# A change to a kernel

A Trainium2 kernel in raw Bass. Each change is traced through the code before it is run; then its result is given, and at the end why.

## The inputs

From the reference program:

~~~python
D_MODEL = 1024
BATCH = 1
SEQ = 256
DEPTH = 2
D_FF = 2816
N_EVEN = (DEPTH + 1) // 2
N_ODD = DEPTH // 2
N_ADA = 9
EPS = 1e-6
NEG_INF = -1e30
Q_BLOCK = 128
CONV_WIDTH = 512
CONV_GROUPS = 8
CONV_TAPS = 3
MLA_HEADS = 8
MLA_NOPE = 64
MLA_ROPE = 32
MLA_V = 64
Q_LORA = 256
KV_LORA = 128
ROPE_THETA = 10000.0
HY_IN = 3 * CONV_WIDTH + Q_LORA + KV_LORA + MLA_ROPE
HY_MIX = CONV_WIDTH + MLA_HEADS * MLA_V
NSA_HEADS = 16
NSA_KV_HEADS = 2
NSA_GROUP = NSA_HEADS // NSA_KV_HEADS
NSA_DK = 64
CMP_BLOCK = 32
CMP_STRIDE = 16
CMP_HID = 128
SLC_BLOCK = 64
N_SEL = 8
WINDOW = 512
FORCE_SCORE = 1e4
NSA_KV_W = 2 * NSA_KV_HEADS * NSA_DK
NSA_IN = NSA_HEADS * NSA_DK + 3 * NSA_KV_W + 3 * NSA_HEADS
N_MIXERS = 2
CONV_WIDTH_2 = 31
N_HEADS = 8
HEAD_DIM = 64
QK_WIDTH = N_HEADS * 2 * HEAD_DIM
V_WIDTH = N_HEADS * 2 * HEAD_DIM
RMS_EPS = 1e-6
SUBLN_EPS = 1e-5
LN_EPS = 1e-5
N_CONV_LAYERS = (DEPTH + 1) // 2
N_ATTN_LAYERS = DEPTH // 2
_drawn_inputs = setup_inputs
def setup_inputs(seed=0):
    out = dict(first_inputs(seed))
    for name, value in second_inputs(seed + 1).items():
        if name != "x":
            out[name + "_2"] = value
    return out
def setup_inputs(seed=0):
    import zlib
    import numpy as np
    out = dict(_drawn_inputs(seed))
    spreads = {}
    factors = {'norm_g': 3.615,
     'hy_q_norm': 8.0,
     'hy_kv_norm': 8.0,
     'nsa_cmp_pe': 21.264,
     'nsa_gate_b': 23.262,
     'attn_lambda_q1_2': 6.694,
     'attn_lambda_q2_2': 3.944,
     'conv_b_pw1_2': 2.667,
     'conv_ln_b_2': 2.809}
    for name, (base, spread) in spreads.items():
        noise = np.random.default_rng([zlib.crc32(name.encode()), seed]).standard_normal(out[name].shape)
        drawn = base * np.exp(spread * noise) if base else spread * noise
        out[name] = __import__('jax').numpy.asarray(drawn.astype(out[name].dtype))
    for name, factor in factors.items():
        out[name] = (out[name] * factor).astype(out[name].dtype)
    return out
~~~

## The kernel

This version passes the check below. Parts that the changes do not touch are left out, as marked.

~~~python
import math
from contextlib import ExitStack
from itertools import groupby
import numpy as np
import concourse.bass as bass
from concourse import mybir
F32 = mybir.dt.float32
F32R = mybir.dt.float32r
BF16 = mybir.dt.bfloat16
I32 = mybir.dt.int32
ALU = mybir.AluOpType
ACT = mybir.ActivationFunctionType
AXX = mybir.AxisListType.X
P = 128
# ... lines 15 to 17 left out
KD = D // P
FF = 2816
STEP = 2 * P
NSTEP = FF // STEP
SLAB = 2048
# ... lines 23 to 25 left out
PAIR = 4
NPAIR = 2 * NADA * KD // PAIR
# ... lines 28 to 30 left out
A, B = 0, 1
# ... lines 32 to 65 left out
class Count(dict):
    def take(self, name, n=1):
        v = self.get(name, 0)
        self[name] = v + n
        return v
def program(nc, x_in, pos_in, vec_in, con_in, ada_in, stream_in, out):
    ctx = ExitStack()
    with ctx:
        def sb(name, shape, dt=F32):
            return ctx.enter_context(nc.sbuf_tensor(name, shape, dt))
        def ps(name, shape):
            return ctx.enter_context(nc.psum_tensor(name, shape, F32))
        def sem(name):
            return ctx.enter_context(nc.semaphore(name))
# ... lines 80 to 83 left out
        ada_acc = sb("ada_acc", [P, PAIR * P])
# ... lines 85 to 92 left out
        z_hi = sb("z_hi", [P, 2 * T], F32R)
        z_lo = sb("z_lo", [P, 2 * T], F32R)
# ... lines 95 to 107 left out
        ones = {n: sb(f"ones{n}", [P, P]) for n in (1024, 256, 128)}
        one = sb("one", [P, 2])
        ident_b = sb("ident_b", [P, P], BF16)
        causal_b = sb("causal_b", [P, P], BF16)
        dist_b = sb("dist_b", [P, TT, T], BF16)
# ... lines 113 to 118 stand in the diff
        qT = sb("qT", [P, KD, T])
        kT = sb("kT", [P, KD, T])
        vt = sb("vt", [P, TT, D])
        ot = sb("ot", [P, TT, D])
        pr = sb("pr", [P, 3, 2 * T])
# ... lines 124 to 131 left out
        Y = ps("Y", [P, KD, T])
        AB = ps("AB", [P, 2, 512])
        M = ps("M", [P, 512])
# ... lines 135 to 144 left out
        ada_mac = sem("ada_mac")
        ada_cols = sem("ada_cols")
# ... lines 147 to 151 left out
        const_ready = sem("const_ready")
# ... lines 153 to 190 left out
        pt_ready = sem("pt_ready")
        pv_done = sem("pv_done")
        o_read = sem("o_read")
        sqrt_ready = sem("sqrt_ready")
        yg_ready = sem("yg_ready")
# ... lines 196 to 201 stand in the diff
        head_root = sem("head_root")
        nsa_ot = sem("nsa_ot")
        turned = sem("turned")
        cmp_copied = sem("cmp_copied")
        blk_ready = sem("blk_ready")
# ... lines 207 to 247 left out
        NSLAB = sum({"ffn": 3 * NSTEP, "hybrid": 14, "nsa": 16, "conformer": 12, "diff": 16}.get(kind, 0)
                    for kind, *_ in plan)
# ... lines 250 to 257 left out
        ADA_FFN = {0: (4, 10), 1: (16, 10), 2: (26, 8), 3: (34, 2)}
        ADA_MIX = (14, 15)
        ADA_BEGIN = 4
        ADA_PE = 2
        WIDE = P
# ... lines 263 to 356 left out
        y_tok = by_token(Y[:, 0:2 * TT, :].rearrange("p (t s) n -> p t (s n)", t=TT))
        ab_tok = by_token(AB[:, :, :])
        def tok(t_):
            return t_[:, :].rearrange("p (t n) -> p t n", t=TT)
        def result_bank(eng, c, n, b):
            last = c["slab"] - c["ahead"] - 1
# ... lines 363 to 367 left out
            else:
                eng.wait_ge(used[last % 3], last // 3 + 1)
        @block.sync
        def _(sp):
# ... lines 372 to 389 left out
            def load_ada(buf, q, done):
                if done is not None:
                    sp.wait_ge(ada_mac, done)
                sp.dma_start(ada_raw[:, buf, :], ada_in[bass.ds(q, 1), :, :].rearrange("a p n -> (a p) n")
                             ).then_inc(ada_in_[buf], 16)
            def begin():
# ... lines 396 to 404 left out
                sp.wait_ge(ada_mac, KD)
# ... lines 406 to 410 left out
            def ffn(f):
                q0, n_ada = ADA_FFN.get(f, (0, 0))
# ... lines 413 to 418 left out
                j0 = c.take("slab", 3 * NSTEP - 3) - 1
                (sa, na), (sb_, nb), (sw, nw) = step_slots(j0)
                def step(i, ada, a):
                    load_unit(sb_, i * 3 + (j0 - 3), 1, i + nb)
                    load(sw, i * 3 + (j0 - 1), i + nw)
                    if ada:
                        load_ada(0, i + (q0 - 1), i * KD + KD * (q0 - 1 - ADA_PE))
                    if a:
                        load_unit(sa, i * 3 + j0, 0, i + (na + 1))
                for flags, run in groupby(range(1, NSTEP), lambda i: (i <= n_ada, i < NSTEP - 1)):
                    run = list(run)
                    with sp.Fori(run[0], run[-1] + 1) as i:
                        step(i, *flags)
# ... lines 432 to 438 left out
            def hybrid():
# ... lines 440 to 445 left out
                load_ada(0, ADA_MIX[0], KD * (ADA_MIX[0] - ADA_PE))
                some(HY_SLABS[3:9])
                load_ada(0, ADA_MIX[1], KD * (ADA_MIX[1] - ADA_PE))
# ... lines 449 to 461 left out
        def _(pe):
# ... lines 463 to 466 left out
                return hi[j % 3], lo[j % 3], used[j % 3]
            def cols(q):
                pe.wait_ge(ada_mac, q * KD + KD * (1 - ADA_PE))
                for j in range(PAIR):
# ... lines 471 to 476 stand in the diff
            def begin():
                def acc_cols(q, n, acc):
                    pe.wait_ge(ada_mac, n * KD)
                    for j in range(PAIR):
                        mm = nc.tensor.matmul(first_bank(q)[:, j * WIDE:(j + 1) * WIDE], acc[:, j * P:(j + 1) * P],
                                              one[:, 0:1].to_broadcast([P, WIDE]), start=True, stop=True)
                    mm.then_inc(ada_first, 1)
                def matvec(q, buf):
                    w = ada_chunks(buf)
                    for j in range(PAIR):
                        for k in range(KD):
                            mm = nc.tensor.matmul(first_bank(q)[:, j * WIDE:(j + 1) * WIDE],
                                                  w[k][:, j * P:(j + 1) * P], cact[:, k:k + 1].to_broadcast([P, WIDE]),
                                                  start=(k == 0), stop=(k == KD - 1))
                    mm.then_inc(ada_first, 1)
                pe.wait_ge(const_ready, 1)
# ... lines 493 to 497 left out
                acc_cols(0, 1, ada_acc)
# ... lines 499 to 503 left out
                for j in range(PAIR):
                    for k in range(KD // 2):
                        nc.tensor.matmul(first_bank(3)[:, j * WIDE:(j + 1) * WIDE], w[k][:, j * P:(j + 1) * P],
                                         cact[:, k:k + 1].to_broadcast([P, WIDE]), start=(j == 0 and k == 0), stop=False,
# ... lines 508 to 510 left out
                for j in range(PAIR):
                    mm = nc.tensor.matmul(first_bank(3)[:, j * WIDE:(j + 1) * WIDE], ada_acc[:, j * P:(j + 1) * P],
                                          one[:, 0:1].to_broadcast([P, WIDE]), start=False, stop=True,
                                          skip_group_check=True)
                mm.then_inc(ada_first, 1)
            def sums(parts, ones_):
                for i, (done, n, sq) in enumerate(parts):
                    pe.wait_ge(done, n)
                    for t in range(TT):
                        mm = nc.tensor.matmul(M[:, t * WIDE:(t + 1) * WIDE], sq[:, t * P:(t + 1) * P], ones_[:, 0:WIDE],
# ... lines 521 to 523 left out
            def spread(fill=None):
# ... lines 525 to 527 left out
                for t in range(TT):
                    mm = nc.tensor.matmul(N[:, t * P:(t + 1) * P], root[:, t:t + 1].to_broadcast([P, P]),
# ... lines 530 to 569 left out
            def first_up():
                c.take("half")
                js = [c.take("slab") for _ in range(2)]
                for part, j in enumerate(js):
                    pe.wait_ge(lo_done[j % 3], j // 3 + 1)
                    w_hi, w_lo = unit(j % 3)
                    for kk in range(KD // 2):
                        k = part * KD // 2 + kk
                        if k:
                            wait_h(k)
                            for t in range(TT):
                                mm = mm3_tok(y_tok[:, t], k, t, w_hi[:, kk], w_lo[:, kk], False, k == KD - 1)
                            continue
                        pe.wait_ge(hh_ready, c["h"] - KD + 1)
                        for t in range(TT):
                            for w in (w_hi, w_lo):
                                nc.tensor.matmul(y_tok[:, t], h_hi[:, 0, t * P:(t + 1) * P], w[:, 0], start=w is w_hi,
                                                 stop=False)
                        wait_h(0)
                        for t in range(TT):
                            nc.tensor.matmul(y_tok[:, t], h_lo[:, 0, t * P:(t + 1) * P], w_hi[:, 0], start=False,
                                             stop=False)
                    mm.then_inc(used[j % 3], 1)
            def turn_gated(done):
                pe.wait_ge(gf_done, done)
                for t in range(TT):
                    for cc in range(2):
                        mm = nc.tensor.transpose(N[:, cc * T + t * P:cc * T + (t + 1) * P],
                                                 gf[:, t * T + cc * P:t * T + (cc + 1) * P], ident[:, :])
                mm.then_inc(g_turned, 1)
            def by_chunk(banks):
                js = [c.take("slab") for _ in banks]
                half = c.take("half") + 1
                pe.wait_ge(hh_ready, c["h"] - KD + 1)
                for i, (j, bank) in enumerate(zip(js, banks)):
# ... lines 605 to 615 left out
                for k in range(1, KD):
                    wait_h(k)
                    for i, (j, bank) in enumerate(zip(js, banks)):
# ... lines 619 to 628 left out
            def down(slot, t_hi=g_hi, t_lo=g_lo, first=False, last=False, between=None):
                for n in range(KD):
                    if n == KD // 2 and between:
                        between()
                    for cc in range(2):
                        at = cc * D + n * P
                        mm = mm3(Y[:, n, :], hi[slot][:, at:at + P], lo[slot][:, at:at + P],
                                 t_hi[:, cc * T:(cc + 1) * T], t_lo[:, cc * T:(cc + 1) * T],
                                 first and n % 2 == 0 and cc == 0, False, skip_group_check=True)
                    if last and n % 2 and n < KD - 1:
# ... lines 639 to 645 stand in the diff
                    sums([(acc_ready, f - 3, rstd)], ones[1024])
                    c.take("stat")
                ring = step_slots(c.take("slab", 3 * NSTEP - 3))
                def step(i, ada, first=False, last=False):
                    pe.wait_ge(lo_done[ring[0][0]], i + (ring[0][1] + 1))
                    up(ring[0][0], 0)
                    if first:
                        turn_gated(i + g0)
                    pe.wait_ge(lo_done[ring[1][0]], i + (ring[1][1] + 1))
                    up(ring[1][0], 1)
                    pe.wait_ge(lo_done[ring[2][0]], i + (ring[2][1] + 1))
# ... lines 657 to 663 stand in the diff
                for ada, run in groupby(range(2, NSTEP - 1), lambda i: i <= n_ada):
                    run = list(run)
                    with pe.Fori(run[0], run[-1] + 1) as i:
                        step(i, ada)
                step(NSTEP - 1, NSTEP - 1 <= n_ada, last=True)
                j = c.take("slab")
                pe.wait_ge(lo_done[j % 3], j // 3 + 1)
                pe.wait_ge(glo_done, g0 + NSTEP)
                down(j % 3, z_hi, z_lo, last=True)
# ... lines 673 to 692 left out
            def features(outs, paced=False):
                w_hi, w_lo, done = slab()
# ... lines 695 to 701 left out
                return mm.then_inc(done, 1)
            def tokens(outs, n):
                w_hi, w_lo, done = slab()
# ... lines 705 to 709 left out
                return mm.then_inc(done, 1)
# ... lines 711 to 714 left out
            def out_product_of(h0):
                parts_of = {}
                def part(j, chunks):
                    if chunks[0] == 0:
                        parts_of[j] = slab()
                    w_hi, w_lo, done = parts_of[j]
# ... lines 721 to 726 left out
                    if chunks[-1] == KD - 1:
                        mm.then_inc(done, 1)
# ... lines 729 to 739 left out
            def attention(groups, lead, beside=None):
                g0 = c.take("grp", len(groups))
# ... lines 742 to 787 left out
                def values(g):
                    G, gr = g0 + g, groups[g]
                    pe.wait_ge(pt_ready, G + 1)
                    if "values" in gr:
                        done, count = values_read[gr["values"]]
                        pe.wait_ge(done, count)
# ... lines 794 to 814 left out
            def hybrid():
                held = {}
                def half(cc, outs=None):
                    if cc == 0:
                        held["slab"], held["outs"] = slab(), halves(outs if outs is not None else result(held["reader"]))
                    w_hi, w_lo, done = held["slab"]
# ... lines 821 to 824 left out
                    if cc == 1:
                        mm.then_inc(done, 1)
# ... lines 827 to 846 left out
                w_hi, w_lo, done = slab()
                pe.wait_ge(read_act, c["read_a"])
                pe.wait_ge(lat_ready, 1)
                for h in range(0, 8, 2):
# ... lines 851 to 856 left out
                    mm.then_inc(res_ready if h < 6 else done, 1)
# ... lines 858 to 860 left out
                w_hi, w_lo, done = slab()
# ... lines 862 to 868 left out
                for i in range(4):
# ... lines 870 to 876 left out
                    mm.then_inc(res_ready if i < 3 else done, 1)
# ... lines 878 to 882 left out
                def piece(reader, cc):
                    def run():
# ... lines 885 to 889 left out
                def out_part(j, chunks):
                    if chunks[0] == 0:
                        held["out", j] = slab()
                    w_hi, w_lo, done = held["out", j]
# ... lines 894 to 905 left out
                    if chunks[-1] == KD - 1:
                        mm.then_inc(done, 1)
# ... lines 908 to 927 left out
            def nsa():
                by_chunk([y_bank(0), y_bank(1)])
                features(halves(result("a")))
                def parts(w, outs, which):
                    w_hi, w_lo, done = w
                    for i in which:
# ... lines 934 to 937 left out
                        if i == 2 * KD - 1:
                            mm.then_inc(done, 1)
                def compressed(kv, between):
                    w_hi, w_lo, done = held["c"] if kv else slab()
# ... lines 942 to 944 left out
                    for j in range(16):
# ... lines 946 to 948 left out
                        if j == 15:
                            mm.then_inc(done, 1)
# ... lines 951 to 954 left out
                def gate_part(k):
                    if k == 0:
                        held["g"] = slab()
                    w_hi, w_lo, done = held["g"]
# ... lines 959 to 961 left out
                    if k == KD - 1:
                        mm.then_inc(done, 1)
# ... lines 964 to 973 left out
                def token_part(i):
                    if i == 0:
                        held["v"], held["vouts"] = slab(), halves(result("d"))
                    w_hi, w_lo, done = held["v"]
# ... lines 978 to 981 left out
                    if i == 2 * KD - 1:
                        mm.then_inc(done, 1)
# ... lines 984 to 1023 left out
                part = out_product_of(c["h"])
# ... lines 1025 to 1058 left out
            def diff():
# ... lines 1060 to 1068 left out
                def feature_half(cc):
                    if cc == 0:
                        held["slab"], held["outs"] = slab(), halves(result("a"))
                    w_hi, w_lo, done = held["slab"]
# ... lines 1073 to 1076 left out
                    if cc == 1:
                        mm.then_inc(done, 1)
                def token_half(t):
                    if t == 0:
                        held["slab"], held["outs"] = slab(), halves(result("a"))
                    w_hi, w_lo, done = held["slab"]
# ... lines 1083 to 1086 left out
                    if t == 1:
                        mm.then_inc(done, 1)
# ... lines 1089 to 1101 left out
                def keys_then_values(pair):
                    def run():
# ... lines 1104 to 1107 left out
                def values(pair):
                    def run():
# ... lines 1110 to 1114 left out
                part = out_product_of(c["h"])
# ... lines 1116 to 1131 left out
        def _(pool):
# ... lines 1133 to 1151 left out
        def _(act):
# ... lines 1153 to 1157 left out
            def split(slot, n):
# ... lines 1159 to 1161 left out
                nc.scalar.activation(hi[slot][:, :], raw[slot][:, :], ACT.Copy).then_inc(hi_done[slot], 1)
            def next_slab():
                if c.get("ahead", 0):
# ... lines 1165 to 1168 left out
            def ahead(n=2):
                n = min(n, NSLAB - c.get("slab", 0))
                for _ in range(n):
                    next_slab()
                c["ahead"] = n
            def begin():
                act.wait_ge(vec_loaded, 16)
                nc.scalar.activation(cact[:, :], v("c", 0, 8), ACT.Silu).then_inc(act_ready, 1)
                act.wait_ge(const_ready, 1)
                sqrt_table()
                act.wait_ge(x_loaded, 16)
                act.wait_ge(const_ready, 2)
# ... lines 1181 to 1183 left out
            def deviation(eps=eps_):
                act.wait_ge(stat_ready, c.take("stat") + 1)
                nc.scalar.activation(root[:, :], M[:, 0:TT * WIDE:WIDE], ACT.Sqrt, bias=eps[:, 0:1]).then_inc(sqrt_ready, 1)
            def sqrt_table():
                nc.scalar.activation(eps_[:, 1:2], eps_[:, 0:1], ACT.Sqrt)
            def squares():
                for k in range(KD):
                    if c.get("x_new"):
# ... lines 1192 to 1197 left out
            def norm(n):
                c.take("hh", KD)
                if n in DEFERRED:
                    g = pre_gain(n)
                    for k in range(KD):
                        act.wait_ge(x_new, c["x_new"] - KD + k + 1)
                        nc.scalar.activation(h_hi[:, k, :], x[:, k, :], ACT.Copy, scale=g[:, k:k + 1]
# ... lines 1205 to 1211 left out
                for k in range(KD):
# ... lines 1213 to 1215 left out
                                             bias=modv(n // 3, 3 * (n % 3), k)).then_inc(hh_ready, 1)
                    else:
                        nc.scalar.activation(h_hi[:, k, :], hf[:, k, :], ACT.Copy).then_inc(hh_ready, 1)
            def g_split(g, to=g_hi):
# ... lines 1220 to 1225 stand in the diff
                next_slab()
                if f == 0:
                    rope_tables()
                j0 = c.take("slab", 3 * NSTEP - 4) - 1
                (sa, na), (sb_, nb), (sw, nw) = step_slots(j0)
                def silu_of(a, slot, n):
                    act.wait_ge(used[slot], n)
                    if f >= 4:
                        for t in range(TT):
                            ins = nc.scalar.activation(silu[:, t * T:(t + 1) * T], a[:, t], ACT.Silu,
                                                       scale=root[:, t:t + 1])
# ... lines 1237 to 1243 stand in the diff
                    silu_of(a_, slot_b, n_b)
                    if not (first and f >= 4):
                        split(sb_, i + nb)
                    split(sw, i + nw)
# ... lines 1248 to 1257 stand in the diff
                g_split(g0 + NSTEP - 1, z_hi)
                if f >= 4:
                    c.take("stat")
                sqrt_table()
                ahead()
            def add(n):
                c.take("x_new", KD)
                if n >= 6:
                    last = c["slab"] - c["ahead"] - 1
                    for b in range(KD // 2):
                        if n % 3 == 1:
# ... lines 1269 to 1274 left out
                            j = last - 3 + b
# ... lines 1276 to 1283 left out
                    else:
                        act.wait_ge(gate_set, c.take("gate_set") + 1)
                        for k in (KD - 2, KD - 1):
                            nc.scalar.activation(hf[:, k, :], Y[:, k, :], ACT.Copy, scale=gate[:, k:k + 1]
# ... lines 1288 to 1311 left out
            def attention(groups, lead, beside=None, evict=None):
                g0 = c.take("grp", len(groups))
# ... lines 1314 to 1342 left out
                for g in range(len(groups) - lead - 2, len(groups)):
                    if evict and (g == len(groups) - 1 or groups[g + 1]["batch"] != groups[g]["batch"]):
                        act.wait_ge(pv_done, g0 + g + 1)
# ... lines 1346 to 1355 left out
            def hybrid():
# ... lines 1357 to 1387 left out
                nc.scalar.activation(z_hi[:, 0:T], hf[:, 3, :], ACT.Copy).then_inc(lat_hi, 1)
# ... lines 1389 to 1427 left out
            def nsa():
# ... lines 1429 to 1442 left out
                for kv in range(2):
                    act.wait_ge(blk_ready, kv + 1)
                    nc.scalar.activation((g_hi, z_hi)[kv][:, 0:32 * NCMP], blocks[kv], ACT.Copy).then_inc(cmp_hi, 1)
# ... lines 1446 to 1458 left out
                nc.scalar.activation(hid[:, :], M[:, 0:2 * NCMP], ACT.Silu).then_inc(hid_ready, 1)
                ready(5)
                nc.scalar.activation(gate_rows, y_bank(2)[0:48, 0:T], ACT.Copy).then_inc(gate_copied, 1)
# ... lines 1462 to 1495 left out
            def conformer():
# ... lines 1497 to 1523 left out
                for k in range(KD + 1):
# ... lines 1525 to 1527 left out
                    if k:
                        act.wait_ge(ln_silu, k)
                        nc.scalar.activation(h_hi[:, k - 1, :], kT[:, k - 1, :], ACT.Copy).then_inc(hh_ready, 1)
# ... lines 1531 to 1591 left out
        def _(dve):
# ... lines 1593 to 1597 left out
            def split(slot, n):
                dve.wait_ge(hi_done[slot], n + 1)
                nc.vector.tensor_tensor(lo[slot][:, :], raw[slot][:, :], hi[slot][:, :].bitcast(F32),
                                        ALU.subtract).then_inc(lo_done[slot], 1)
            def next_slab():
                if c.get("ahead", 0):
# ... lines 1604 to 1607 left out
            def ahead(n=2):
                n = min(n, NSLAB - c.get("slab", 0))
                for _ in range(n):
                    next_slab()
                c["ahead"] = n
            def low_part(j, part):
                slot, at = j % 3, slice(part * SLAB // 2, (part + 1) * SLAB // 2)
                dve.wait_ge(hi_done[slot], j // 3 + 1)
                nc.vector.tensor_tensor(lo[slot][:, at], raw[slot][:, at], hi[slot][:, at].bitcast(F32), ALU.subtract
                                        ).then_inc(lo_done[slot] if part else lo_half, 1)
# ... lines 1618 to 1620 left out
            def mac(buf, q, n, acc=ada_acc):
                dve.wait_ge(ada_in_[buf], n * 16 + 16)
                w = ada_chunks(buf)
                nc.vector.tensor_scalar(acc[:, :], w[0], cact[:, 0:1], None, ALU.mult).then_inc(ada_mac, 1)
                for k in range(1, KD):
                    dve.wait_ge(ada_mac, q * KD + (k - ADA_PE * KD))
                    nc.vector.scalar_tensor_tensor(acc[:, :], w[k], cact[:, k:k + 1], acc[:, :],
                                                   ALU.mult, ALU.add).then_inc(ada_mac, 1)
            def first_mod(q, n):
                dve.wait_ge(ada_first, n)
                nc.vector.tensor_tensor(mod[:, q * PAIR:(q + 1) * PAIR], first_bank(q)[:, 0:PAIR * WIDE:WIDE],
                                        v("ada_b", q * PAIR, PAIR), ALU.add).then_inc(ada_mod, 1)
            def mod_out(q):
                dve.wait_ge(ada_cols, q + (1 - ADA_BEGIN))
                at = q * PAIR
                b = vec[:, bass.ds(at + VEC["ada_b"][0], PAIR)]
                nc.vector.tensor_tensor(mod[:, bass.ds(at, PAIR)], M[:, 0:PAIR * WIDE:WIDE], b, ALU.add).then_inc(ada_mod, 1)
            def begin():
                nc.vector.memset(one[:, :], 1.0)
                nc.vector.memset(eps_[:, :], EPS)
                nc.vector.memset(ln_eps[:, :], 1e-5)
                for n, t in ones.items():
                    nc.vector.memset(t[:, :], 1.0 / n)
# ... lines 1644 to 1649 stand in the diff
                con = hf[:, :, :].rearrange("p k t -> p (k t)")
                nc.vector.tensor_copy(ident[:, :], con[:, 0:P])
                nc.vector.tensor_copy(ident_b[:, :], con[:, 0:P])
                nc.vector.tensor_copy(causal_b[:, :], con[:, CON["causal"]:CON["causal"] + P])
                nc.vector.tensor_copy(dist_b[:, :, :].rearrange("p a b -> p (a b)"),
                                      con[:, CON["dist"]:CON["dist"] + TT * T])
                nc.vector.tensor_copy(cmp_b[:, :, :].rearrange("p a b -> p (a b)"),
                                      con[:, CON["cmp"]:CON["cmp"] + TT * NCMP])
                for h in range(8):
                    nc.vector.tensor_scalar(slope_b[:, h, :], con[:, 0:P], -SLOPES[h], None, ALU.mult)
                nc.vector.tensor_copy(small[:, 0:4], con[:, CON["row_ok"]:CON["row_ok"] + 4]
                                      ).then_inc(const_ready, 1)
                mac(1, ADA_PE + 1, 0, gf)
                root_of_sqrt()
                first_mod(1, 1)
                first_mod(0, 2)
                first_mod(2, 3)
                next_slab()
                dve.wait_ge(ada_late[1], 16)
                w = ada_chunks(0)
                for k in range(KD // 2, KD):
                    if k == KD // 2:
                        ins = nc.vector.tensor_scalar(ada_acc[:, :], w[k], cact[:, k:k + 1], None, ALU.mult)
                    else:
                        dve.wait_ge(ada_part, k - KD // 2)
                        ins = nc.vector.scalar_tensor_tensor(ada_acc[:, :], w[k], cact[:, k:k + 1], ada_acc[:, :],
# ... lines 1676 to 1680 left out
                dve.wait_ge(rstd_ready, c["stat"] - c.get("unspread", 0))
                c["ada0"] = 1
            def rope_angles():
# ... lines 1684 to 1689 left out
                dve.wait_ge(const_ready, 2)
# ... lines 1691 to 1700 left out
            def rsqrt(y, value, t, done=None):
                link(nc.vector.tensor_scalar(y.bitcast(I32), value.bitcast(I32), -0.5, float(0x5f3759df),
                                             ALU.mult, ALU.add))
                for step in range(3):
                    link(nc.vector.tensor_tensor(t, value, y, ALU.mult))
                    link(nc.vector.scalar_tensor_tensor(t, t, -0.5, y, ALU.mult, ALU.mult))
                    last = nc.vector.scalar_tensor_tensor(y, t, 1.5, y, ALU.add, ALU.mult)
                    if step == 2 and done is not None:
                        last.then_inc(done, 1)
                    else:
                        link(last)
            def root_of(eps, scale=None):
                dve.wait_ge(stat_ready, c.take("stat") + 1)
                vh, tmp = var[:, 0:TT], var[:, TT:2 * TT]
                link(nc.vector.tensor_scalar(vh, M[:, 0:TT * WIDE:WIDE], eps, -0.5, ALU.add, ALU.mult))
                link(nc.vector.tensor_scalar(root[:, :].bitcast(I32), vh.bitcast(I32), -0.5, RSQRT_SEED,
                                             ALU.mult, ALU.add))
                for step in range(3):
# ... lines 1719 to 1723 left out
                    last = step == 2 and scale is None
                    for t in range(TT):
                        y = root[:, t:t + 1]
                        dve.wait_ge(dve_link, at + t + 1)
                        nc.vector.scalar_tensor_tensor(y, tmp[:, t:t + 1], 1.5, y, ALU.add, ALU.mult
                                                       ).then_inc(root_ready if last else dve_link, 1)
# ... lines 1730 to 1735 left out
            def root_of_sqrt(eps=EPS):
# ... lines 1737 to 1739 left out
                nc.vector.tensor_scalar(vh, M[:, 0:TT * WIDE:WIDE], eps, -0.5, ALU.add, ALU.mult).then_inc(dve_link, 1)
# ... lines 1741 to 1752 left out
            def rstd_of(eps, scale=None, copy=True):
                root_of(eps, scale)
                dve.wait_ge(rstd_ready, c["stat"] - c.get("unspread", 0))
                if copy:
                    link(nc.vector.tensor_copy(rstd[:, :], N[:, 0:T]))
            def low_half(n, k):
                dve.wait_ge(hh_ready, c["hh"] + k + 1)
                nc.vector.scalar_tensor_tensor(h_lo[:, k, :], x[:, k, :], pre_gain(n)[:, k:k + 1],
                                               h_hi[:, k, :].bitcast(F32), ALU.mult, ALU.subtract).then_inc(h_ready, 1)
# ... lines 1762 to 1766 left out
            def norm(n):
# ... lines 1768 to 1782 left out
                if n:
                    root_of_sqrt()
                    dve.wait_ge(rstd_ready, c["stat"] - c.get("unspread", 0))
# ... lines 1786 to 1788 left out
                for k in range(KD + 1):
# ... lines 1790 to 1794 left out
                    if k:
                        j = k - 1
                        dve.wait_ge(hh_ready, hh0 + k)
                        if n < 6:
                            ins = nc.vector.scalar_tensor_tensor(
                                h_lo[:, j, :], hf[:, j, :], modv(n // 3, 3 * (n % 3), j),
                                h_hi[:, j, :].bitcast(F32), ALU.add, ALU.subtract)
                        else:
                            ins = nc.vector.tensor_tensor(h_lo[:, j, :], hf[:, j, :], h_hi[:, j, :].bitcast(F32),
                                                          ALU.subtract)
# ... lines 1805 to 1816 left out
                ins.then_inc(gf_done, 1)
            def gate_lo(g, to_hi=g_hi, to_lo=g_lo):
                dve.wait_ge(ghi_done, g + 1)
                nc.vector.tensor_tensor(to_lo[:, :], N[:, :], to_hi[:, :].bitcast(F32), ALU.subtract
                                        ).then_inc(glo_done, 1)
# ... lines 1822 to 1827 stand in the diff
                next_slab()
                if f >= 4:
                    root_of(EPS)
                    c.take("unspread")
                j0 = c.take("slab", 3 * NSTEP - 4) - 1
                (sa, na), (sb_, nb), (sw, nw) = step_slots(j0)
# ... lines 1834 to 1836 left out
                def step(i, b, out_, mac_, a, first=False):
                    if first and f >= 4:
                        split(sb_, i + nb)
                    gated(i + (g0 - 1), b)
                    if not (first and f >= 4):
                        split(sb_, i + nb)
                    split(sw, i + nw)
                    gate_lo(i + (g0 - 1))
                    if out_:
                        mod_out(i + (q0 - 2))
                    if mac_:
# ... lines 1848 to 1853 stand in the diff
                    with dve.Fori(run[0], run[-1] + 1) as i:
                        step(i, ab_tok[:, :, B], *flags)
                next_slab()
                gated(g0 + NSTEP - 1, ab_tok[:, :, B])
                gate_lo(g0 + NSTEP - 1, z_hi, z_lo)
                if n_ada == NSTEP - 1:
                    c["last_mod"] = q0 + NSTEP - 2
                if n_ada:
                    c["mod"] = q0 + n_ada
            def add(n):
                c.take("x_new", KD)
                half = 0.5 if n % 3 != 1 else 1.0
                j0 = c["slab"]
                n_ahead = min(2, NSLAB - j0)
                yg0 = (n - 6) * KD - 2 * c.get("by_act", 0)
                def gates_():
                    if n < 6:
                        if c.get("last_mod"):
# ... lines 1872 to 1885 left out
                def first_low():
                    if n_ahead:
                        split(j0 % 3, j0 // 3)
                def second_low():
                    if n_ahead:
                        low_part(j0 + 1, 0)
                        c["half_of"] = j0 + 1
# ... lines 1893 to 1931 left out
                dve.wait_ge(rstd_ready, c["stat"] - c.get("unspread", 0))
# ... lines 1933 to 1951 left out
            def final():
                c.take("x_new", KD)
                root_of_sqrt()
                dve.wait_ge(rstd_ready, c["stat"] - c.get("unspread", 0))
# ... lines 1956 to 1985 left out
            def attention(groups, lead, batch, beside=None):
                n = len(groups)
                g0 = c.take("grp", n)
                b0 = c.take("batch", groups[-1]["batch"] + 1)
                for s_ in range(n + lead + 2):
# ... lines 1991 to 2011 left out
                    if s_ >= lead + 2:
                        g = s_ - lead - 2
                        if g == n - 1 or groups[g + 1]["batch"] != groups[g]["batch"]:
                            bt = groups[g]["batch"]
                            if "maps" not in groups[g]:
                                dve.wait_ge(pv_done, g0 + g + 1)
                            batch(bt, b0 + bt)
            def turn(n_chunks, gain_=None, first=0, own=None):
                for m in range(n_chunks // 2):
                    bk = bank() if own is None else own
                    dve.wait_ge(hh_ready, c["hh"] - KD + first + 2 * m + 2)
# ... lines 2023 to 2031 left out
            def hybrid():
# ... lines 2033 to 2044 left out
                nc.vector.tensor_scalar(vh, M[:, 0:2 * TT * WIDE:WIDE], EPS, -0.5, ALU.add, ALU.mult).then_inc(dve_link, 1)
# ... lines 2046 to 2052 left out
                dve.wait_ge(rstd_ready, c["stat"] - c.get("unspread", 0))
# ... lines 2054 to 2112 left out
                def gated_low(m):
                    dve.wait_ge(yc_hi, m + 1)
                    nc.vector.tensor_tensor((g_lo, z_lo)[m][:, :], y_conv(m), (g_hi, z_hi)[m][:, :].bitcast(F32),
                                            ALU.subtract).then_inc(yc_split, 1)
# ... lines 2117 to 2128 left out
            def nsa():
# ... lines 2130 to 2138 left out
                def block_low(kv):
                    dve.wait_ge(cmp_hi, kv + 1)
                    th, tl = ((g_hi, g_lo), (z_hi, z_lo))[kv]
                    nc.vector.tensor_tensor(tl[:, 0:32 * NCMP], blocks[kv], th[:, 0:32 * NCMP].bitcast(F32),
                                            ALU.subtract).then_inc(cmp_in, 1)
# ... lines 2144 to 2167 left out
                for t in range(TT):
                    g0 = gates[:, t, 0:48:3]
# ... lines 2170 to 2224 left out
            def conformer():
# ... lines 2226 to 2264 left out
                for k in range(KD):
                    nc.vector.tensor_tensor(qT[:, k, :], qT[:, k, :], mu, ALU.subtract).then_inc(cen_ready, 1)
                root_of_sqrt(1e-5)
                dve.wait_ge(rstd_ready, c["stat"] - c.get("unspread", 0))
                hh0 = c.take("hh", KD)
                c.take("h", KD)
                for k in range(KD + 2):
# ... lines 2272 to 2274 left out
                    if k >= 2:
                        dve.wait_ge(hh_ready, hh0 + k - 1)
                        nc.vector.tensor_tensor(h_lo[:, k - 2, :], kT[:, k - 2, :], h_hi[:, k - 2, :].bitcast(F32),
                                                ALU.subtract).then_inc(h_ready, 1)
                next_slab()
            def diff():
# ... lines 2281 to 2292 left out
                def last_pairs():
                    first = diff_sums[:, :, 0:4:2]
# ... lines 2295 to 2309 left out
                def batch(b_, bt):
# ... lines 2311 to 2317 left out
                    first = diff_sums[:, 2 * pair % 4:2 * pair % 4 + 2, 0:4:2]
# ... lines 2319 to 2324 left out
                    nc.vector.tensor_tensor(o, o, rec[:, 0:4].rearrange("p (t h) -> p t h", t=TT).unsqueeze(3
                                            ).to_broadcast([P, TT, 2, P]), ALU.mult).then_inc(ot_ready, 1)
# ... lines 2327 to 2428 left out
    for name, (_, n) in VEC.items():
        assert parts[name].shape == (P, n), name
    return np.concatenate([parts[name] for name in VEC], axis=1)
def layout(inputs):
    i = {k: np.asarray(a) for k, a in inputs.items()}
    ada = i["ada_w"].reshape(2, KD, P, NPAIR // 2, PAIR * P).transpose(0, 3, 2, 1, 4).reshape(NPAIR, P, 2 * SLAB)
# ... lines 2435 to 2453 left out
~~~

## The check

Each version is built for the chip and then run in the instruction-level simulator with its race detector on. The run must end, and the outputs must be finite and agree with the reference within bounds. A version can fail by a data race, a semaphore race, a deadlock, NaN or inf, wrong values, a read of memory that it has not written, or a refusal by the build. The simulator fills memory that was never written with NaN and refuses most reads of bytes that still belong to an earlier tile.

## Change 1, to the kernel above

~~~diff
--- before.py
+++ after.py
@@ -113,6 +113,7 @@
         cmp_b = sb("cmp_b", [P, TT, NCMP], BF16)
         slope_b = sb("slope_b", [P, 8, P], BF16)
         zero_b = sb("zero_b", [P, 512], BF16)
+        ones_r = sb("ones_r", [P, P], F32R)
         small = sb("small", [P, 208])
         hid = sb("hid", [P, 2 * NCMP])
         hid4 = sb("hid4", [P, 2, 4 * NCMP])
@@ -196,6 +197,8 @@
         yg_last = sem("yg_last")
         acc_ready = sem("acc_ready")
         g_turned = sem("g_turned")
+        ada_hi = sem("ada_hi")
+        ada_lo = sem("ada_lo")
         ot_ready = sem("ot_ready")
         maps_ready = sem("maps_ready")
         head_var = sem("head_var")
@@ -471,6 +474,13 @@
                     mm = nc.tensor.matmul(M[:, j * WIDE:(j + 1) * WIDE], ada_acc[:, j * P:(j + 1) * P],
                                           one[:, 0:1].to_broadcast([P, WIDE]), start=True, stop=True)
                 mm.then_inc(ada_cols, 1)
+            def cols_split(done):
+                pe.wait_ge(ada_lo, done)
+                for j in range(PAIR):
+                    for part, w in enumerate((z_hi, z_lo)):
+                        mm = nc.tensor.matmul(M[:, j * WIDE:(j + 1) * WIDE], w[:, j * P:(j + 1) * P],
+                                              ones_r[:, :], start=part == 0, stop=part == 1)
+                mm.then_inc(ada_cols, 1)
             def keep_warm(n):
                 for _ in range(n):
                     nc.tensor.matmul(AB[:, 1, :], zero_b[:, 0:P], zero_b[:, :], start=True, stop=True)
@@ -639,7 +649,8 @@
                         mm.then_inc(y_ready, 1)
                 mm.then_inc(used[slot], 1)
             def ffn(f):
-                q0, n_ada = ADA_FFN.get(f, (0, 0))
+                _, n_ada = ADA_FFN.get(f, (0, 0))
+                a0 = c.take("ada", n_ada)
                 g0 = c.take("g", NSTEP)
                 first_up()
                 if f >= 4:
@@ -657,7 +668,7 @@
                     pe.wait_ge(glo_done, i + g0)
                     down(ring[2][0], first=first, between=(lambda: turn_gated(i + (g0 + 1))) if last else None)
                     if ada:
-                        cols(i + (q0 - 1))
+                        cols_split(i + a0)
                     if not last:
                         turn_gated(i + (g0 + 1))
                 step(1, n_ada > 0, first=True)
@@ -1220,6 +1231,7 @@
                 act.wait_ge(g_turned, g + 1)
                 nc.scalar.activation(to[:, :], N[:, :], ACT.Copy).then_inc(ghi_done, 1)
             def ffn(f):
+                q0, n_ada = ADA_FFN.get(f, (0, 0))
                 g0 = c.take("g", NSTEP)
                 next_slab()
                 next_slab()
@@ -1237,7 +1249,10 @@
                     else:
                         ins = nc.scalar.activation(tok(silu), a, ACT.Silu)
                     ins.then_inc(silu_done, 1)
-                def step(i, a_, slot_b, n_b, first=False, a=True):
+                def ada_split(i):
+                    act.wait_ge(ada_mac, i * KD + KD * (q0 - ADA_PE))
+                    nc.scalar.activation(z_hi[:, :], ada_acc[:, :], ACT.Copy).then_inc(ada_hi, 1)
+                def step(i, a_, slot_b, n_b, first=False, a=True, ada=False):
                     if first and f >= 4:
                         split(sb_, i + nb)
                         act.wait_ge(root_ready, TT * c["stat"] + TT)
@@ -1248,10 +1263,13 @@
                     g_split(i + (g0 - 1))
                     if a:
                         split(sa, i + (na + 1))
-                step(1, y_tok[:, :, A], (j0 - 1) % 3, (j0 - 1) // 3 + 1, first=True)
-                with act.Fori(2, NSTEP - 1) as i:
-                    step(i, ab_tok[:, :, A], sb_, i + nb)
-                step(NSTEP - 1, ab_tok[:, :, A], sb_, NSTEP - 1 + nb, a=False)
+                    if ada:
+                        ada_split(i)
+                step(1, y_tok[:, :, A], (j0 - 1) % 3, (j0 - 1) // 3 + 1, first=True, ada=n_ada > 0)
+                for flags, run in groupby(range(2, NSTEP), lambda i: (i < NSTEP - 1, i <= n_ada)):
+                    run = list(run)
+                    with act.Fori(run[0], run[-1] + 1) as i:
+                        step(i, ab_tok[:, :, A], sb_, i + nb, False, *flags)
                 j = c["slab"] - 2
                 next_slab()
                 silu_of(ab_tok[:, :, A], j % 3, j // 3 + 1)
@@ -1644,6 +1662,7 @@
                 nc.vector.memset(pr[:, :, :], 0.0)
                 nc.vector.memset(small[:, :], 0.0)
                 nc.vector.memset(zero_b[:, :], 0.0).then_inc(const_ready, 1)
+                nc.vector.tensor_copy(ones_r[:, :], one[:, 0:1].to_broadcast([P, P]))
                 dve.wait_ge(act_ready, 1)
                 mac(0, ADA_PE, 0)
                 dve.wait_ge(con_loaded, 16)
@@ -1822,6 +1841,7 @@
             def ffn(f):
                 q0, n_ada = ADA_FFN.get(f, (0, 0))
                 a0 = c.take("ada0", n_ada)
+                a1 = c.take("ada", n_ada)
                 g0 = c.take("g", NSTEP)
                 next_slab()
                 next_slab()
@@ -1848,6 +1868,10 @@
                         mac(0, i + (q0 - 1), i + (a0 - 1))
                     if a:
                         split(sa, i + (na + 1))
+                    if mac_:
+                        dve.wait_ge(ada_hi, i + a1)
+                        nc.vector.tensor_tensor(z_lo[:, :], ada_acc[:, :], z_hi[:, :].bitcast(F32), ALU.subtract
+                                                ).then_inc(ada_lo, 1)
                 step(1, y_tok[:, :, B], False, n_ada > 0, True, first=True)
                 for flags, run in groupby(range(2, NSTEP), lambda i: (i <= n_ada + 1, i <= n_ada, i < NSTEP - 1)):
                     run = list(run)
~~~

### Trace

1. Hunks in order.
- Buffer `ones_r`, [P, P] F32R, 512 bytes per partition.
- Semaphores `ada_hi`, `ada_lo`.
- PE `cols_split(done)`: waits `ada_lo`, reads `z_hi`, `z_lo`, `ones_r`, writes `M[:, 0:512]`, increments `ada_cols`.
- PE `ffn`: `a0 = c.take("ada", n_ada)` replaces `q0`.
- PE `step`: `cols_split(i + a0)` replaces `cols(i + (q0 - 1))`.
- ACT `ffn`: reads `q0, n_ada`.
- ACT `ada_split(i)`: waits `ada_mac`, copies `ada_acc` to `z_hi`, increments `ada_hi`; `step` gains `ada`.
- ACT loop: regrouped by `(i < NSTEP - 1, i <= n_ada)`.
- DVE `begin`: `tensor_copy(ones_r, one broadcast)`.
- DVE `ffn`: takes `a1`; after `split(sa, ...)` waits `ada_hi`, writes `z_lo`, increments `ada_lo`.

2. `ones_r` and operand shapes. The sum of SBUF use cannot be formed from the printed lines; 512 bytes is small growth. `z_hi` is [P, 2*T]; with T = 256 it holds 512 columns, the same as `ada_acc` at PAIR*P = 512, so the ACT copy and the DVE subtract match in shape. In `cols_split` both operands are F32R in SBUF, N = 128, and the output `M[:, j*128:(j+1)*128]` stays inside one 2 KiB bank. Each j group opens with start at part 0 and closes at part 1 before the next j opens, so no two groups are open together. Legal.

3. Who writes `ones_r` before PE reads it? The copy sits before `mac(0, ADA_PE, 0)` on DVE. PE reads it only after `ada_lo`, incremented by a much later DVE instruction, so that side is ordered. The copy reads `one`, written by `memset(one[:, :], 1.0)` eight DVE instructions earlier with no wait between. The Trainium skill's VectorE page says the drain does not make a same-engine read after write safe, yet reports that one intervening DVE op removed the stale read in its measurement. Eight intervene here. Whether the detector objects is open; no value is likely to be stale. It stays a possible finding.

4. Counts. Before ffn 0, `begin` runs two macs, leaving `ada_mac` at 16. Step i = 1 with q0 = 4 brings it to 24; `ada_split(1)` waits 1*8 + 8*(4-2) = 24. It agrees. Step 10 waits 80 + 16 = 96, after ten macs 16 + 80 = 96. `ada_hi` and `ada_lo` grow by one per step; offsets are 0 for f = 0, then 10, 20, 28 from `c.take("ada", n_ada)` on both PE and DVE. `ada_hi >= i + a1` and `ada_lo >= i + a0` are met by the right increments. The two mixer passes 14 and 15 are not in `ffn`, and do not touch these semaphores in the printed lines.

5. ACT regrouping for f = 0: NSTEP = 2816/256 = 11, n_ada = 10. Step 1 runs alone; i = 2..9 has flags (True, True), i = 10 has (False, True). `step(i, ..., False, *flags)` gives first=False, a, ada in that order. Trip 10 skips `split(sa)` as before and runs `ada_split(10)`.

6. Deadlock? In step i, ACT does `g_split`, `split(sa)`, then `ada_split(i)`, which needs mac i. DVE does `gate_lo` (needs `ghi_done` from that `g_split`), `mod_out`, mac i, `split(sa)` (needs `hi_done` from the ACT split ahead of `ada_split`), then waits `ada_hi`. PE finishes `down`, then waits `ada_lo`. No item waits on something queued behind it. No cycle shows.

7. Steady-state reuse of `z_hi`, i = 1 to 2. ACT `ada_split(2)` overwrites `z_hi`, which PE's `cols_split(1)` read. What orders them? DVE step 2 runs `mod_out(i + (q0 - 2))` = `mod_out(4)`, which waits `ada_cols >= 4 + (1 - 4)` = 1, the increment ending `cols_split(1)`. The mac of step 2 follows, and `ada_split(2)` waits for that mac. So the overwrite is ordered, and the overwrite of `z_lo` as well. The ACT read of `ada_acc` is also covered: mac 2 comes after the DVE wait on `ada_hi` 1, so the ACT read has ended. A middle trip, i = 6: `mod_out(8)` waits 5, which `cols_split(5)` gives. Closed.

8. The end of the loop: `z_hi` and `z_lo` have another use, the last gated half. ACT ends with `g_split(g0 + NSTEP - 1, z_hi)`, DVE with `gate_lo(g0 + NSTEP - 1, z_hi, z_lo)`, and PE with `down(j % 3, z_hi, z_lo, last=True)`. For f = 0 and f = 1, n_ada = 10 = NSTEP - 1, so step 10 also performs `cols_split`. Is `cols_split(10)` finished reading before those writes?

9. PE queue in step 10: the two `up` calls, wait `glo_done`, then `down(..., between=(lambda: turn_gated(i + (g0 + 1))) if last else None)`. `down` calls `between()` at n == KD // 2 = 4, so the transposes that increment `g_turned` to g0 + 11 are issued halfway through `down`. The rest of `down` (n = 4..7) follows, and only after that `if ada: cols_split(i + a0)`.

10. ACT queue after `ada_split(10)`: `next_slab()`, `silu_of(...)`, then `g_split(g0 + 10, z_hi)`, whose only wait is `act.wait_ge(g_turned, g + 1)` with g + 1 = g0 + 11. That count is reached by the transposes of step 9, ahead of `cols_split(10)` on PE. Could an unseen wait in `gated` or `next_slab` stand for the ordering? `g_turned` 11 needs the gated value through `gf_done`, which needs the silu behind `next_slab`; were any of these to wait on `cols_split(10)`, PE would stick at `turn_gated`, before issuing it. So no such wait can exist in a version that advances. After `g_turned`, nothing remains but the write.

11. So ACT may write `z_hi` with the gated half while PE is still in the second half of `down` or in `cols_split(10)`. DVE `gate_lo` waits only `ghi_done` and writes `z_lo` likewise; `mod_out` for this last group is postponed (`c["last_mod"] = q0 + NSTEP - 2`) to `add`, after those writes. `cols_split(10)` then reads overwritten or half-overwritten bytes. The old `cols` read `ada_acc`, which no tail instruction writes.

12. Remaining cases: f = 2 (n_ada 8) and f = 3 (n_ada 2) end their splits earlier; `mod_out` in step n_ada + 1 waits for the last `cols_split`, so their tails are ordered.

13. Weighing. The overwrite of `z_hi` at the tail of ffn 0 is unordered on every schedule and should be reported as a data race; wrong modulation columns would be its effect. The unlinked read of `one` in step 3 would, if flagged, fall in the same class and earlier. The forecast is a data race.

Verdict before the run: it fails with a data race (chance of passing: 4 in 100).

### Result

The version failed with a data race.

~~~text
RaceCondition: Single-core race (core 0)
READ(one) without proper synchronization with prior op WRITE(one) which is DVE instruction #1, but this READ is only synchronized with DVE instructions through #0.
Prior Instruction I-11226 : DVE Memset out=[dt.float32@one_set:[[2, 128], [1, 2]]] mode=Const constant=1065353216 
Current Instruction I-11235 : DVE TensorCopy out=[dt.float32r@ones_r_set:[[128, 128], [1, 128]]] in=[dt.float32@one_set:[[2, 128], [0, 128]]] 
~~~

## Trying a fix

Step 3 found the reported READ(one): I-11235 copies `one` into `ones_r` after memset I-11226, DVE #1, with DVE synchronised only through #0. Waiting for `const_ready` 1 covers that memset. Step 11's tail overwrite of `z_hi`/`z_lo` is also unordered; ACT needs `ada_cols` before its last `g_split`.

~~~diff
--- before.py
+++ after.py
@@ -1274,4 +1274,6 @@
                 next_slab()
                 silu_of(ab_tok[:, :, A], j % 3, j // 3 + 1)
+                if n_ada == NSTEP - 1:
+                    act.wait_ge(ada_cols, q0 + n_ada - ADA_BEGIN)
                 g_split(g0 + NSTEP - 1, z_hi)
                 if f >= 4:
@@ -1663,4 +1665,5 @@
                 nc.vector.memset(small[:, :], 0.0)
                 nc.vector.memset(zero_b[:, :], 0.0).then_inc(const_ready, 1)
+                dve.wait_ge(const_ready, 1)
                 nc.vector.tensor_copy(ones_r[:, :], one[:, 0:1].to_broadcast([P, P]))
                 dve.wait_ge(act_ready, 1)
~~~

The `const_ready` wait follows every memset it must cover. The ACT wait asks 10 in ffn 0 and 22 in ffn 1, as `mod_out` does, and DVE inherits the order through `ghi_done`. `cols_split(10)` itself needs only `ada_lo` 10, issued before the DVE tail; the `turn_gated` ahead of it on PE needs `gf_done` from that tail, behind the last `silu_of`, which ACT issues before its new wait, so no cycle shows. Left-out uses of the `ada` counter or of `z_hi` and `z_lo` are the remaining risk; a pass is likely. Chance of passing: 83 in 100.

The patched version passed the check.

The pass bears out the `const_ready` wait: queue order plus one count orders the copy, a cure. No run tested the ACT wait alone, so step 11's race is neither shown nor its repair proven, and the patched version was not run on a chip. The wait for 10 or 22 gives up the overlap of the last `g_split` with the second half of `down` and the last `cols_split`. Issuing `cols_split` before `turn_gated` inside `between` is another place to mend. For ffn 1 the last count of `ada_lo` is 20, not the 10 of "needs only `ada_lo` 10".

## Why change 1 failed

The detector does not let queue order alone cover a read after a write on DVE; a wait or an explicit drain must. An increment on a later memset helps only an engine that waits for it, directly or through an increment that another engine makes after such a wait. Before the change, the printed readers of `one` in `begin` were on PE, behind `pe.wait_ge(const_ready, 1)`.

A chip would probably not be harmed. The VectorE page of the Trainium skill says such a read needs a semaphore, yet measured that one intervening DVE op removes the stale read. There the message is stricter than the measurement.

The trace in hindsight. The forecast was right, but it rested mainly on another cause: step 13 put the tail overwrite of `z_hi` first, while the reported pair is the one step 3 left as "a possible finding". The result settles that doubt: the detector objects.

Step 3, "eight DVE instructions earlier", is false: the copy is the ninth after the memset. "Eight intervene" is right.

Steps 8 to 11 follow from printed lines: `g_turned` is raised inside `down`, before `cols_split(10)` is issued. The first run stopped earlier, so no run showed this race. The patched version leaves that PE order alone and makes ACT wait for `ada_cols` before its last `g_split`; DVE's `gate_lo` follows through `ghi_done`.

To carry over. When an instruction is added that reads what an earlier instruction of the same engine wrote, look for a semaphore wait between the two that covers the write. The increment may sit on the write or on a later compute instruction of that queue, but it orders the read only if the engine waits for it, directly or through another engine, before the read.
